# A change to a kernel

A Trainium2 kernel in Tile. Each change is traced through the code before it is run; then its result is given, and at the end why.

## The inputs

From the reference program:

~~~python
D_MODEL = 1024
BATCH = 1
SEQ = 1024
DEPTH = 1
DEC_BATCH = 8
DEC_SEQ = 16
PAST_LEN = 128
CHUNK = 64
LEFT_CHUNKS = 8
ATTN_REACH = LEFT_CHUNKS * CHUNK
N_HEADS_A = 8
HEAD_DIM_A = 64
D_A = N_HEADS_A * HEAD_DIM_A
REL_CLIP = 128
N_REL = 2 * REL_CLIP + 1
MLP_CHUNK = 128
N_GROUPS_B = 4
D_B = 512
GROUP_DIM_B = D_B // N_GROUPS_B
D_FF = ((8 * D_MODEL // 3 + 255) // 256) * 256
CONV_W = 3
N_BRANCH = 2
D_IN = 3 * D_A + 2 * D_B + N_BRANCH * D_MODEL
EPS = 1e-6
kernel_name = 'streaming_band_attn_spatial_gating_convffn'
_first_inputs = setup_inputs
_narrow_inputs = setup_inputs
~~~

The reference program's inputs, by name, type and shape:

~~~text
x_prompt: float32 [1, 1024, 1024]
x_sample: float32 [8, 16, 1024]
cache_attn_k: float32 [1, 8, 128, 8, 64]
cache_attn_v: float32 [1, 8, 128, 8, 64]
cache_ffn_conv: float32 [1, 8, 2, 2816]
c_prompt: float32 [1, 1024]
c_sample: float32 [8, 1024]
norm1_g: float32 [1, 1024]
norm2_g: float32 [1, 1024]
w_ada: float32 [1, 1024, 6144]
b_ada: float32 [1, 6144]
w_in: float32 [1, 1024, 4608]
q_norm_g: float32 [1, 64]
k_norm_g: float32 [1, 64]
rel_bias: float32 [1, 8, 257]
v_norm_g: float32 [1, 512]
w_spatial: float32 [1, 4, 128, 128]
b_spatial: float32 [1, 4, 128]
w_out_a: float32 [1, 512, 1024]
w_out_b: float32 [1, 512, 1024]
w_out: float32 [1, 1024, 1024]
w_ffn_in: float32 [1, 1024, 5632]
ffn_conv_w: float32 [1, 3, 2816]
ffn_conv_b: float32 [1, 2816]
w_ffn_out: float32 [1, 2816, 1024]
~~~

## The kernel

This version passes the check below. Parts that the changes do not touch are left out, as marked.

~~~python
from contextlib import ExitStack
from itertools import zip_longest
import concourse.bass as bass
import concourse.tile as tile
from concourse import mybir
from concourse._compat import with_exitstack
from concourse.masks import make_identity
F32 = mybir.dt.float32
F32R = mybir.dt.float32r
AF = mybir.ActivationFunctionType
ALU = mybir.AluOpType
AX = mybir.AxisListType
P = 128
D = 1024
KD = D // P
SEQ = 1024
NTP = SEQ // P
NT = NTP + 1
TOK = NT * P
CH = 384
NC = TOK // CH
QB = TOK // 4
DB, DS = 8, 16
H, DH = 8, 64
DA = H * DH
NPAIR = H // 2
NREL = 257
BAND = 640
DFF = 2816
NF = DFF // P
EPS = 1e-6
NEG = -1.0e30
@with_exitstack
def tile_layer(ctx: ExitStack, tc: tile.TileContext, io):
    nc = tc.nc
    pe, act, dve, pool, sp = nc.tensor, nc.scalar, nc.vector, nc.gpsimd, nc.sync
    ctx_h = ExitStack()
    const = ctx.enter_context(tc.tile_pool(name="const", bufs=1))
    xp = ctx.enter_context(tc.tile_pool(name="xp", bufs=1))
    wp = ctx.enter_context(tc.tile_pool(name="wp", bufs=9))
    wst = ctx.enter_context(tc.tile_pool(name="wst", bufs=5))
    slot = ctx.enter_context(tc.tile_pool(name="slot", bufs=14))
    psums = ctx.enter_context(ExitStack())
    banks = {}
    def psum_phase(mm, tp, s):
        psums.close()
        pl = psums.enter_context(tc.tile_pool(name=f"psum{mm}{tp}{s}", bufs=1, space=bass.MemoryType.PSUM))
        banks.update(pool=pl, mm=mm, tp=tp, s=s)
    psum_phase(3, 3, 1)
    dram = ctx.enter_context(tc.tile_pool(name="dram", bufs=1, space=bass.MemoryType.DRAM))
    def dap(t, off, ap):
        return bass.AP(tensor=t.tensor, offset=t.offset + off, ap=ap)
    def stile(n, name, dt=F32):
        t = slot.tile([P, 1152], dt, tag="s", name=name)
        return t[:, :n]
    def mmps(name, n=512):
        return banks["pool"].tile([P, 512], F32, tag="mm", name=name, bufs=banks["mm"])[:, :n]
    def tpps(name, n=512):
        return banks["pool"].tile([P, 512], F32, tag="tp", name=name, bufs=banks["tp"])[:, :n]
    def sps2(name):
        return banks["pool"].tile([P, 2, 512], F32, tag="s", name=name, bufs=banks["s"])
    def split(hi, lo, src, eng=None):
        act.activation(hi, src, AF.Copy)
        (eng or dve).tensor_tensor(lo, src, hi.bitcast(F32), ALU.subtract)
    def load_w(src, shape, name, eng=None):
        n = 1
        for s in shape:
            n *= s
        st = wst.tile([P, 512], F32, tag="wst", name=f"{name}s")
        dst = st[:, :n]
        if len(shape) == 2:
            dst = dst.rearrange("p (a b) -> p a b", a=shape[0])
        if len(shape) == 3:
            dst = dst.rearrange("p (c a b) -> p c a b", c=shape[0], a=shape[1])
            for i in range(shape[0]):
                sp.dma_start(dst[:, i], src[:, i])
        else:
            sp.dma_start(dst, src)
        w = wp.tile([P, 2, 512], F32R, tag="w", name=name)
        split(w[:, 0, :n], w[:, 1, :n], st[:, :n], eng)
        return w
    def mm3(ps, pairs):
        n = len(pairs)
        for i, (ah, al, bh, bl) in enumerate(pairs):
            pe.matmul(ps, lhsT=ah, rhs=bh, start=(i == 0), stop=False)
            pe.matmul(ps, lhsT=ah, rhs=bl, start=False, stop=False)
            pe.matmul(ps, lhsT=al, rhs=bh, start=False, stop=(i == n - 1))
    def mm_tok(ps, xT, w, t, n):
        c, o = divmod(t * P, CH)
        hi, lo = xT[0][c], xT[1][c]
        mm3(ps, [(hi[:, k, o:o + P], lo[:, k, o:o + P], w[k][:, 0, :n], w[k][:, 1, :n]) for k in range(len(w))])
    def mm_feat(ps, xT, w, o, c):
        hi, lo = xT[0][c], xT[1][c]
        mm3(ps, [(w[k][:, 0, o:o + P], w[k][:, 1, o:o + P], hi[:, k, :], lo[:, k, :]) for k in range(len(w))])
    def new_xT(name):
        return [[xp.tile([P, KD, CH], F32R, tag=f"x{a}{c}", name=f"{name}{a}{c}") for c in range(NC)] for a in range(2)]
    ident = const.tile([P, P], F32, name="ident")
    make_identity(nc, ident)
    mhalf = const.tile([P, 4], F32, name="mhalf")
    pool.memset(mhalf, -0.5)
    def rstd_of(ss, n, width, pl, name):
        r = pl.tile([P, n], F32, tag=f"rs{n}", name=name, bufs=3)
        pool.tensor_scalar(r, ss, 1.0 / width, EPS, ALU.mult, ALU.add)
        pool.tensor_tensor(r, r, mhalf[:, 0:n], ALU.pow)
        return r
    NPAR = 2 * KD + KD + KD + 4 * NF + 1
    parT = const.tile([P, P], F32, name="parT")
    G2 = const.tile([P, KD, 9], F32, name="G2")
    S2 = const.tile([P, KD, 9], F32, name="S2")
    ada_d = dram.tile([3, P, 512], F32, name="ada_d")
    mb_d = dram.tile([KD, P, TOK], F32, name="mb_d")
    ga_d = dram.tile([KD, P, TOK], F32, name="ga_d")
    x1_d = dram.tile([TOK, D], F32, name="x1_d")
    aT_d = [dram.tile([P, TOK], F32, name=f"aT_d{f}") for f in range(NF)]
    rel_d = dram.tile([H, 512], F32, name="rel_d")
    relx_d = dram.tile([H, P, 512], F32, name="relx_d")
    x_p = io["x_prompt"].rearrange("b s d -> (b s) d")
    x_s = io["x_sample"].rearrange("b s d -> (b s) d")
    def xrows(t):
        return x_p[t * P:(t + 1) * P, :] if t < NTP else x_s
    w_in = io["w_in"][0]
    w_ada = io["w_ada"][0]
    cond = ctx_h.enter_context(tc.tile_pool(name="cond", bufs=1))
    cT = cond.tile([P, KD, 32], F32, name="cT")
    bp = ctx_h.enter_context(tc.tile_pool(name="bp", bufs=1))
    G1 = bp.tile([P, KD, 9], F32, name="G1")
    S1 = bp.tile([P, KD, 9], F32, name="S1")
    craw = stile(D, "craw")
    parr = cond.tile([P, P], F32, name="parr")
# ... lines 130 to 132 left out
    def load_x(c):
        buf = xp.tile([P, 3, D], F32, tag=f"x{c}2", name=f"xin{c}") if c < 2 else None
        for t in range(3 * c, 3 * c + 3):
            xts[t] = stile(D, f"x{t}") if buf is None else buf[:, t - 3 * c, :]
            sp.dma_start(xts[t], xrows(t))
            little()
            yield
    small = []
    def little():
        if small:
            sp.dma_start(*small.pop(0))
    def feat_rows(t):
        return t.rearrange("o (f p) -> (o f) p", p=P)
# ... lines 146 to 148 left out
    for src, n in rowsrc:
# ... lines 150 to 153 left out
    def load_ada(q):
        for u in (0, 2, 1, 3):
            dst = stile(D, f"adaw0_{q}_{u}").rearrange("p (k n) -> p k n", k=4)
            c0 = (u // 2) * D + q * 256
            r0 = (u % 2) * 512
            sp.dma_start(dst, w_ada[r0:r0 + 512, c0:c0 + 256].rearrange("(k r) n -> r k n", k=4))
            little()
            ada_u[q, u] = dst
            yield
    def both(*gens):
        for _ in zip_longest(*gens):
            pass
    both(load_ada(0), load_x(0))
    def load_block(src, n0, n, name, nk=KD, eng=None):
        return [load_w(src[k * P:(k + 1) * P, n0:n0 + n], [n], f"{name}_{k}", eng) for k in range(nk)]
    def load_pairs(src, n0, name, nk=KD):
        w = []
        for k in range(0, nk, 2):
            t = load_w(src[k * P:(k + 2) * P, n0:n0 + 256].rearrange("(k r) n -> r k n", k=2), [2, 256], f"{name}_{k}")
            w += [t[:, :, 0:256], t[:, :, 256:512]]
        return w
# ... lines 175 to 177 left out
    ps = tpps("cps")
# ... lines 179 to 181 left out
    def normalise(xt, pl, jk, nm):
        ss = pl.tile([P, 1], F32, tag="ss", name=f"{nm}ss", bufs=4)
        act.activation(jk, xt, AF.Square, accum_out=ss)
        r = rstd_of(ss, 1, D, pl, f"{nm}r")
        dve.tensor_scalar(xt, xt, r, None, ALU.mult)
    def transpose_k(c, k, xs, nm):
        ps = tpps(f"{nm}ps{c}_{k}", CH)
        for i in range(3):
            pe.transpose(ps[:, i * P:(i + 1) * P], xs[i][:, k * P:(k + 1) * P], ident)
        return ps
    def modulate(xT, c, k, x, G, S, pl, nm, tag="modt", bufs=3):
        npr = CH if c < NC - 1 else CH - P
        t = pl.tile([P, CH], F32, tag=tag, name=f"{nm}t{c}_{k}", bufs=bufs)
        hi, lo = xT[0][c][:, k, :], xT[1][c][:, k, :]
# ... lines 196 to 221 left out
    def ada_T(sb, g):
        pst = tpps(f"adat{g}")
        for b in range(4):
            pe.transpose(pst[:, b * P:(b + 1) * P], sb[:, b * P:(b + 1) * P], ident)
        return pst.rearrange("p (b j r) -> p j b r", b=4, j=4)
    def bc9(v):
        return v.unsqueeze(2).to_broadcast([P, KD, 9])
    h1T = new_xT("h1T")
    wv = []
    NE = 5
    vbps = [mmps(f"vbps{t}") for t in range(3)]
    jps = sps2("jps").rearrange("p a b -> p (a b)")
    def mm_tok_k(ps, xT, w, t, k, n):
        c, o = divmod(t * P, CH)
        ah, al = xT[0][c][:, k, o:o + P], xT[1][c][:, k, o:o + P]
        pe.matmul(ps, lhsT=ah, rhs=w[:, 0, :n], start=(k == 0), stop=False)
        pe.matmul(ps, lhsT=ah, rhs=w[:, 1, :n], start=False, stop=False)
        pe.matmul(ps, lhsT=al, rhs=w[:, 0, :n], start=False, stop=(k == KD - 1))
    def vb_early(q, c):
        for k in (2 * q, 2 * q + 1):
            for t in range(3 * c, min(3 * c + 3, NE)):
                mm_tok_k(vbps[t], h1T, wv[k], t, k, 512)
    def load_wv(q):
        for k in (2 * q, 2 * q + 1):
            wv.append(load_w(w_in[k * P:(k + 1) * P, 2048:2560], [512], f"wv_{k}", pool))
    def ada_mm(q):
        ps = tpps(f"adaps0_{q}", P)
        for k in range(KD):
            for j in range(4):
                pe.matmul(ps[32 * j:32 * j + 32, :], lhsT=cT[:, k, :], rhs=ada_u[q, 2 * (j // 2) + k // 4][:, k % 4, (j % 2) * P:(j % 2 + 1) * P], start=(k == 0), stop=(k == KD - 1))
        return ps
    def shift_scale(q, ps):
        sb = bp.tile([P, P], F32, tag="adasb", name=f"adasb0_{q}", bufs=2)
        dve.tensor_copy(sb, ps)
        pst = tpps(f"adat0_{q}", P)
        pe.transpose(pst, sb, ident)
        pv = pst.rearrange("p (j r) -> p j r", j=4)
        qs = slice(2 * q, 2 * q + 2)
        def per_feature(v):
            return v[:, qs].unsqueeze(2).to_broadcast([P, 2, 9])
        dve.tensor_tensor(G1[:, qs, :], pv[:, 2:4, 0:9], per_feature(adab[:, KD:]), ALU.add)
        dve.tensor_tensor(G1[:, qs, :], G1[:, qs, :], per_feature(n1g), ALU.mult)
        dve.tensor_tensor(S1[:, qs, :], pv[:, 0:2, 0:9], per_feature(adab[:, 0:KD]), ALU.add)
    def modulate_q(c, q):
        for k in (2 * q, 2 * q + 1):
            modulate(h1T, c, k, xk[c][k], G1, S1, bp, "h1")
    xk = []
    ps0 = ada_mm(0)
    ps = tpps("parps")
# ... lines 271 to 278 left out
    qgc = const.tile([P, 1], F32, name="qgc")
# ... lines 280 to 334 left out
    if True:
        vg = bp.tile([P, 512], F32, name="vg")
        sp.dma_start(vg, dap(io["v_norm_g"], 0, [[0, P], [1, 512]]))
        bsp = bp.tile([P, 4, P], F32, name="bsp")
# ... lines 339 to 341 left out
        wsT = bp.tile([P, 4, P], F32, name="wsT")
        ps = tpps("wsps")
# ... lines 344 to 347 left out
        wss = bp.tile([P, 4, P], F32, name="wss")
# ... lines 349 to 352 left out
        def mix_tile(t, vn):
            ws = wsT if t < NTP else wss
            mp = tpps(f"mixps{t}")
            for g in range(4):
                pe.matmul(mp[:, g * P:(g + 1) * P], lhsT=vn[:, g * P:(g + 1) * P], rhs=ws[:, g, :], start=True, stop=True)
            for g in range(4):
                md, ms, bs = mix[g][:, t * P:(t + 1) * P], mp[:, g * P:(g + 1) * P], bsp[:, g, :]
                if t == NTP:
                    md, ms = md.rearrange("p (b s) -> p b s", b=DB), ms.rearrange("p (b s) -> p b s", b=DB)
                    bs = bsp[:, g, 0:DS].unsqueeze(1).to_broadcast([P, DB, DS])
                dve.tensor_tensor(md, ms, bs, ALU.add)
# ... lines 364 to 371 left out
        for t in range(NT):
# ... lines 373 to 377 left out
            gv = bp.tile([P, 512], F32, tag="gv", name=f"gv{t}", bufs=2)
            act.activation(gv, ps, AF.Gelu_apprx_tanh)
            vn = bp.tile([P, 512], F32, tag="vn", name=f"vn{t}", bufs=2)
            ss = bp.tile([P, 1], F32, tag="ss", name=f"vss{t}", bufs=4)
# ... lines 382 to 391 left out
        for g in range(4):
# ... lines 393 to 395 left out
            for c in range(NC):
# ... lines 397 to 399 left out
                u = bp.tile([P, 512], F32, tag="gv", name=f"u{g}_{c}", bufs=2)[:, :CH]
# ... lines 401 to 415 left out
        for blk in range(4):
# ... lines 417 to 435 left out
        for _ in ada_steps:
# ... lines 437 to 439 left out
    with tc.tile_pool(name="atp", bufs=1) as atp:
        kg = atp.tile([P, DH], F32, name="kg")
# ... lines 442 to 447 left out
        def out_rows(new, cached, t, c0, n):
            if t < NTP:
                return io[new].rearrange("o b s h d -> (o b s) (h d)")[(t - 4) * P:(t - 3) * P, c0:c0 + n]
            return io[cached].rearrange("o b s h d -> (o b s) (h d)")[:, c0:c0 + n]
# ... lines 452 to 469 left out
        def project_qk(p):
# ... lines 471 to 495 left out
            for t in range(NT):
                ps = mmps(f"qkps{p}_{t}", 2 * P)
                mm_tok(ps, h1T, w, t, 2 * P)
                qk = atp.tile([P, 2 * P], F32, tag="qk", name=f"qk{p}_{t}", bufs=3)
                act.activation(qk, ps, AF.Square)
                ss = atp.tile([P, 4], F32, tag="ss4", name=f"ss{p}_{t}", bufs=3)
# ... lines 502 to 515 left out
        def softmax_rows(s, ssum, m):
            dve.tensor_scalar(m, m, -1.0, None, ALU.mult)
            act.activation(s, s, AF.Exp, bias=m, accum_out=ssum)
            dve.reciprocal(ssum, ssum)
            dve.tensor_scalar(s, s, ssum, None, ALU.mult)
        def load_bias(p):
            bias = []
            for e in range(2):
                h = 2 * p + e
                b = atp.tile([P, BAND], F32, tag="bias", name=f"bias{h}", bufs=2)
                for i in range(2):
                    sp.dma_start(b[:, 192 * i:192 * (i + 1)], dap(rel_d, h * 512, [[0, P], [1, 192]]))
                sp.dma_start(b[:, 384:640], dap(relx_d, h * P * 512 + 254, [[511, P], [1, 256]]))
                pool.memset(b[0:64, 576:640], NEG)
                pool.memset(b[64:128, 0:64], NEG)
                bias.append(b)
            return bias
        def halves(e):
            return slice(64 * e, 64 * e + 64), slice(64 - 64 * e, 128 - 64 * e)
        qls = [atp.tile([P, 2, P], F32R, name=f"ql{i}") for i in range(2)]
        for ql in qls:
            pool.memset(ql.bitcast(F32), 0.0)
        def queries(p, t):
            qd = atp.tile([P, 2, P], F32R, tag="qd", name=f"qd{p}_{t}", bufs=2)
            ql = qls[t % 2]
            q = qf[:, t * P:(t + 1) * P]
            asked.add((p, t))
            act.activation(qd, q.unsqueeze(1).to_broadcast([P, 2, P]), AF.Copy)
            for e in range(2):
                hs, os_ = halves(e)
                pool.tensor_tensor(ql[hs, e, :], q[hs], qd[hs, e, :].bitcast(F32), ALU.subtract)
                dve.tensor_copy(qd[os_, e, :], q[hs])
            return qd, ql
        def attend(p, t, e, out):
# ... lines 550 to 556 left out
            L = min(BAND, (t + 1) * P)
# ... lines 558 to 568 left out
            s = atp.tile([P, BAND], F32, tag="sc", name=f"sc{p}_{t}_{e}", bufs=2)
            st = atp.tile([P, 4], F32, tag="st", name=f"st{p}_{t}_{e}", bufs=5)
# ... lines 571 to 573 left out
            pT = atp.tile([P, BAND], F32, tag="pT", name=f"pT{p}_{t}_{e}", bufs=3)
# ... lines 575 to 590 left out
        def sample_setup():
            qs = stile(DB * NPAIR * 32 + P, "qbd")
            bc, bn = qs[:, DB * NPAIR * 32:], atp.tile([P, DS], F32, name="bn")
# ... lines 594 to 603 left out
        def sample(b):
# ... lines 605 to 621 left out
            s = atp.tile([P, BAND], F32, tag="sc", name=f"ssc{b}", bufs=2)
            st = atp.tile([P, 4], F32, tag="st", name=f"sst{b}", bufs=5)
            dve.tensor_tensor_reduce(out=s[:, 0:P], in0=sps[:, 0, 0:P], in1=bc, scale=1.0, scalar=-3.0e38, op0=ALU.add, op1=ALU.max, accum_out=st[:, 0:1])
            pool.memset(s[:, P:2 * P], NEG)
            dve.tensor_tensor_reduce(out=s[:, P + DS * b:P + DS * (b + 1)], in0=sps[:, 1, DS * b:DS * (b + 1)], in1=bn, scale=1.0, scalar=-3.0e38, op0=ALU.add, op1=ALU.max, accum_out=st[:, 2:3])
            dve.tensor_tensor(st[:, 0:1], st[:, 0:1], st[:, 2:3], ALU.max)
            softmax_rows(s[:, :2 * P], st[:, 1:2], st[:, 0:1])
            yield
            tp2 = tpps(f"spt{b}")
            for i in range(2):
                pe.transpose(tp2[:, i * P:(i + 1) * P], s[:, i * P:(i + 1) * P], ident)
            pT = atp.tile([P, BAND], F32, tag="pT", name=f"spT{b}", bufs=3)
            act.activation(pT[:, :2 * P], tp2[:, :2 * P], AF.Copy)
            yield
            o = tpps(f"so{b}")
            for a in range(NPAIR):
                rs = slice(32 * a, 32 * a + 32)
                pe.matmul(o[rs, 0:P], lhsT=pT[:, 32 * a:32 * a + 32], rhs=ckv[:, DA + a * P:DA + (a + 1) * P], start=True, stop=False)
                pe.matmul(o[rs, 0:P], lhsT=pT[:, P + 32 * a:P + 32 * a + 32], rhs=sv[:, a * P:(a + 1) * P], start=False, stop=True)
            ob = atp.tile([P, P], F32, tag="qk", name=f"sob{b}", bufs=3)
            dve.tensor_copy(ob, o[:, 0:P])
            yield
            ot = tpps(f"sot{b}")
            pe.transpose(ot[:, 0:P], ob, ident)
            for e in range(2):
                hs = slice(64 * e, 64 * e + 64)
                dve.tensor_copy(oaS[hs, :, DS * b:DS * (b + 1)], ot[hs, 0:P].rearrange("p (a e q) -> p a e q", a=NPAIR, e=2)[:, :, e, :])
            yield
        def gate_a(blk):
            wg = load_pairs(w_in, 2560 + 256 * blk, f"wga{blk}")
            for i in range(2):
                for c in range(NC):
                    ps = mmps(f"gaps{blk}_{i}_{c}", CH)
                    mm_feat(ps, h1T, wg, i * P, c)
                    g = wst.tile([P, 512], F32, tag="wst", name=f"ga{blk}_{i}_{c}")[:, :CH]
                    act.activation(g, ps, AF.Copy)
                    sp.dma_start(ga_d[2 * blk + i, :, c * CH:(c + 1) * CH], g)
                    yield
        for _ in project_v(0):
            pass
        qf = stile(SEQ, "qf")
        sqk = stile(2 * P * NPAIR, "sqk")
        sqT = sqk[:, 0:DA].rearrange("p (a t) -> p a t", a=NPAIR)
        skT = sqk[:, DA:2 * DA].rearrange("p (a t) -> p a t", a=NPAIR)
        qks = [project_qk(p) for p in range(NPAIR)]
        for _ in range(NT):
            next(qks[0])
        gates = (x for blk in range(4) for x in gate_a(blk))
        v23 = project_v(1)
        def rest(p):
            return [(qks[p], 0.3)] * 2
        def qk(p, n=NT):
            return [(qks[p], 2.7)] * n
        def gate(n):
            return [(gates, 3.9)] * n
        v = [(v23, 2.6)] * NT
        fills = [qk(1, 2) + rest(0) + qk(1, NT - 2),
                 v[:2] + rest(1) + v[2:] + qk(2),
                 qk(3, 2) + rest(2) + qk(3, NT - 2),
                 gate(2) + rest(3) + gate(22)]
        live = []
        def step():
            for g in list(live):
                if next(g, live) is live:
                    live.remove(g)
        for p in range(NPAIR):
            out = {}
            units = [(attend(p, t, e, out), 0.4 + min(t + 1, 5) / 5) for t in range(NTP) for e in range(2)]
            if p == NPAIR - 1:
                su = [(sample(b), 0.8) for b in range(DB)]
                units = units[:4] + [u for i in range(DB) for u in (units[4 + i], su[i])] + units[4 + DB:]
            fill = fills[p]
            share = sum(f[1] for f in fill) / sum(u[1] for u in units)
            owed = 0.0
            for u, w in units:
                step()
                next(u)
                live.append(u)
                owed += w * share
                while fill and owed >= 0.5 * fill[0][1]:
                    f, w = fill.pop(0)
                    next(f)
                    owed -= w
            for f, w in fill:
                next(f)
        while live:
            step()
    def gate_rows(g, j, gp, gs):
        base = (g * P + 32 * j) * 512
        sp.dma_start(gp, dap(ada_d, base, [[0, P], [1, 512]]))
        for b in range(DB):
            sp.dma_start(gs[DS * b:DS * (b + 1), :], dap(ada_d, base + (1 + b) * 512, [[0, DS], [1, 512]]))
    psum_phase(6, 2, 0)
    oah = [[], []]
    for p in range(NPAIR):
        hi, lo = stile(TOK, f"oah{p}", F32R), stile(TOK, f"oal{p}", F32R)
        for c in range(NC):
            cs = slice(c * CH, (c + 1) * CH)
            if c < NC - 1:
                split(hi[:, cs], lo[:, cs], oaT[p][:, cs])
            else:
                split(hi[:, c * CH:SEQ], lo[:, c * CH:SEQ], oaT[p][:, c * CH:SEQ])
                split(hi[:, SEQ:], lo[:, SEQ:], oaS[:, p, :])
        oah[0].append(hi)
        oah[1].append(lo)
    mT = new_xT("mT")
    w_a = io["w_out_a"][0]
    with tc.tile_pool(name="mp", bufs=1) as mp_:
        for j in range(KD):
# ... lines 731 to 737 left out
            for c in range(NC):
                cs = slice(c * CH, (c + 1) * CH)
                ps = mmps(f"paps{j}_{c}", CH)
                mm3(ps, [(wa[k][:, 0, i * P:(i + 1) * P], wa[k][:, 1, i * P:(i + 1) * P], oah[0][k][:, cs], oah[1][k][:, cs]) for k in range(4)])
                m = mp_.tile([P, CH], F32, tag="m", name=f"m{j}_{c}", bufs=3)
                dve.tensor_tensor(m, ps, sga[:, cs], ALU.mult)
                pool.tensor_tensor(m, m, mb[:, cs], ALU.add)
                split(mT[0][c][:, j, :], mT[1][c][:, j, :], m)
    NV = 306
    def staged(name, n=512):
        return wst.tile([P, 512], F32, tag="wst", name=name)[:, :n]
    class Operands:
        def __init__(self, u):
            self.u, self.g, self.r = u, {}, {}
        def raws(self, names):
            for n in names:
                self.r[n] = stile(4 * QB, f"raw{n}{self.u}").rearrange("p (k n) -> p k n", k=4)
        def slots(self, names):
            for n in names:
                self.g[n] = [stile(4 * QB, f"op{n}{self.u}", F32R).rearrange("p (k n) -> p k n", k=4)]
        def chunks(self, c, names):
            ts = [xp.tile([P, 10, QB], F32R, tag=f"x{a}{c}", name=f"op{self.u}{a}{c}") for a in range(2)]
            for i, n in enumerate(names[:4]):
                self.g[n] = [ts[i // 2][:, 4 * (i % 2):4 * (i % 2) + 4, :]]
            self.g[names[4]] = [t[:, 8:10, :] for t in ts]
        def at(self, op, k):
            r = []
            for part in "hl":
                g = self.g[op + part]
                r.append(g[0][:, k, :] if len(g) == 1 else g[k // 2][:, k % 2, :])
            return r
        def sum(self, dst, x, y, op, a=0, b=QB):
            dve.tensor_tensor(*(self.r[n][:, :, a:b] for n in (dst, x, y)), op)
        def split(self, op, src):
            h, l, r = self.g[op + "h"], self.g[op + "l"], [self.r[src]]
            n = max(len(h), len(l))
            for i in range(n):
                hh, ll, rr = (g[i] if len(g) == n else g[0][:, 2 * i:2 * i + 2, :] for g in (h, l, r))
                act.activation(hh, rr, AF.Copy)
                dve.tensor_tensor(ll, rr, hh.bitcast(F32), ALU.subtract)
        def modulated(self, name, k, x, o, on_act=True):
            t = self.r[name][:, k % 4, o:o + x.shape[-1]]
            if on_act:
                act.activation(t, x, AF.Identity, bias=S2[:, k, 0:1], scale=G2[:, k, 0:1])
            else:
                dve.tensor_scalar(t, x, G2[:, k, 0:1], S2[:, k, 0:1], ALU.mult, ALU.add)
        def modulated_samples(self, name, h, x, o):
            t = self.r[name][:, :, o:o + P].rearrange("p k (b s) -> p k b s", b=DB)
            ks = slice(4 * h, 4 * h + 4)
            for v, src, op in ((G2, x.rearrange("p (k b s) -> p k b s", k=4, b=DB), ALU.mult), (S2, t, ALU.add)):
                dve.tensor_tensor(t, src, v[:, ks, 1:9].unsqueeze(3).to_broadcast([P, 4, DB, DS]), op)
    def x1_T(ts, k, nm):
        ps = tpps(f"h2ps{nm}_{k}", P * len(ts))
        for i, t in enumerate(ts):
            pe.transpose(ps[:, i * P:(i + 1) * P], x1[t][:, k * P:(k + 1) * P], ident)
        return ps
    opnd = [Operands(0), Operands(1)]
    RAWS = ["11", "12", "21", "22"]
    SUMS = {"S1": ("S1", "21", "22", ALU.add), "S3": ("21", "11", "21", ALU.subtract), "S2": ("11", "S1", "11", ALU.subtract), "S4": ("12", "12", "11", ALU.subtract)}
    HOME = {"A11": "11", "A12": "12", "A22": "22", "S1": "S1", "S3": "21", "S2": "11", "S4": "12"}
    def sums(o, names, a=0, b=QB):
        for n in names:
            o.sum(*SUMS[n], a, b)
    def low_slot(o, n):
        o.slots([n + "l"])
        o.split(n, HOME[n])
    def operands_0():
        o = opnd[0]
        o.raws(RAWS[:2])
        for k in range(KD):
            o.modulated(RAWS[k // 4], k, x1_T((0, 1, 2), k, "0")[:, 0:QB], 0)
        yield
        o.raws(RAWS[2:])
        o.chunks(0, ("A11h", "A11l", "A12h", "A12l", "A22h"))
        o.split("A11", "11")
        yield
        for k in range(KD):
            o.modulated(RAWS[2 + k // 4], k, x1_T((2, 3, 4), k, "1")[:, 32:32 + QB], 0)
        o.split("A12", "12")
        yield
        o.raws(["S1"])
        sums(o, ("S1", "S3", "S2"))
        o.chunks(1, ("A22l", "S1h", "S3h", "S2h", "S4h"))
        o.split("A22", "22")
        yield
        sums(o, ("S4",))
        low_slot(o, "S2")
        yield
        low_slot(o, "S1")
        low_slot(o, "S3")
        yield
        low_slot(o, "S4")
        yield
    def operands_1():
        o = opnd[1]
        o.raws(RAWS)
        for k in range(KD):
            ps = x1_T((4, 5, 6), k, "2")
            o.modulated(RAWS[k // 4], k, ps[:, 64:64 + QB], 0)
            o.modulated(RAWS[2 + k // 4], k, ps[:, 64 + QB:], 0)
        for n in ("A11", "A12"):
            o.slots((n + "h", n + "l"))
            o.split(n, HOME[n])
        yield
        o.raws(["S1"])
        for h in range(2):
            ps = tpps(f"h2psS_{h}")
            for i in range(4):
                pe.transpose(ps[:, i * P:(i + 1) * P], x1[NTP][:, (4 * h + i) * P:(4 * h + i + 1) * P], ident)
            o.modulated_samples(RAWS[2 + h], h, ps, QB - P)
        sums(o, ("S1", "S3", "S2", "S4"), QB - P, QB)
        yield
        for h in range(2):
            ps = tpps(f"h2psL_{h}")
            for i in range(4):
                k = 4 * h + i
                pe.transpose(ps[:, i * P:(i + 1) * P], x1[NTP - 1][:, k * P:(k + 1) * P], ident)
                o.modulated(RAWS[2 + h], k, ps[:, i * P:(i + 1) * P], 32, i % 2 == 0)
        sums(o, ("S1", "S3", "S2"), 0, QB - P)
        o.chunks(2, ("A22h", "A22l", "S1h", "S3h", "S2h"))
        low_slot(o, "S2")
        low_slot(o, "S1")
        sums(o, ("S4",), 0, QB - P)
        low_slot(o, "S3")
        o.split("A22", "22")
        o.slots(["S4h"])
        low_slot(o, "S4")
        yield
    g1pool = ExitStack()
    ow = g1pool.enter_context(tc.tile_pool(name="ow", bufs=1))
    g1p, g1s, junk2 = (ow.tile([P, D], F32, name=n) for n in ("g1p", "g1s", "junk2"))
    for j in range(2):
        gate_rows(1, j, g1p[:, 512 * j:512 * (j + 1)], g1s[:, 512 * j:512 * (j + 1)])
    x1 = [stile(D, f"x1_{t}") for t in range(NT)]
    w_o = io["w_out"][0]
    ops0, ops1 = operands_0(), operands_1()
    wo, cur = None, None
    done = set()
    last = NTP - 1
    for blk, t in [(0, t) for t in range(6)] + [(1, t) for t in range(NT)] + [(0, 6), (0, 8), (0, 7)]:
        if blk != cur:
            wo, cur = load_block(w_o, 512 * blk, 512, f"wo{blk}_{t}"), blk
        bs = slice(512 * blk, 512 * (blk + 1))
        xr = ow.tile([P, 512], F32, tag="xr", name=f"xr{blk}_{t}", bufs=4)
        sp.dma_start(xr, xrows(t)[:, bs])
        ps = mmps(f"mxps{blk}_{t}")
        mm_tok(ps, mT, wo, t, 512)
        gt = g1p if t < NTP else g1s
        dve.tensor_tensor(x1[t][:, bs], ps, gt[:, bs], ALU.mult)
        (pool if t < 6 else dve).tensor_tensor(x1[t][:, bs], x1[t][:, bs], xr, ALU.add)
        if t in done:
            sp.dma_start(x1_d[t * P:(t + 1) * P, :], x1[t])
            normalise(x1[t], ow, junk2, f"x1n{t}")
        done.add(t)
        if blk == 1 and t >= 2:
            next(ops0, None)
        if blk == 0 and t in (6, 8):
            next(ops1)
    g1pool.close()
    fp = ctx.enter_context(tc.tile_pool(name="fp", bufs=1))
    glast = fp.tile([P, 512], F32, name="glast")
    ccT = fp.tile([P, 3, P], F32, name="ccT")
    def vtile(name, n=QB):
        return fp.tile([P, NV], F32, tag="v", name=name, bufs=16)[:, :n]
    wfi = io["w_ffn_in"][0].rearrange("(h k p) (a n) -> h p k a n", h=2, p=P, a=2)
    wfo = io["w_ffn_out"][0]
    ccr = staged("ccr").rearrange("p (a b) -> p a b", b=P)
    pool.memset(ccr[:, 2, :], 0.0)
    ccsrc = io["cache_ffn_conv"].rearrange("o b j (f p) -> (o b j f) p", p=P)
    for i in range(3):
        n = min(P, 2 * DB * NF - i * P)
        sp.dma_start(ccr[0:n, i, :], ccsrc[i * P:i * P + n, :])
    ps = tpps("ccps")
    for i in range(3):
        pe.transpose(ps[:, i * P:(i + 1) * P], ccr[:, i, :], ident)
    dve.tensor_copy(ccT, ps[:, 0:3 * P].rearrange("p (a b) -> p a b", a=3))
    ccv = ccT.rearrange("p a b -> p (a b)")[:, 0:2 * DB * NF].rearrange("p (b j f) -> p f b j", b=DB, j=2)
    pool.memset(glast[:, 18 * NF:], 0.0)
    glv = glast[:, 0:18 * NF].rearrange("p (r f) -> p f r", f=NF)
    def up_weights(f, W):
        raw = {}
        for h in range(2):
            for a in range(2):
                t = staged(f"b{f}_{h}{a}")
                sp.dma_start(t.rearrange("p (k n) -> p k n", k=4), wfi[h, :, :, a, f * P:(f + 1) * P])
                raw[h, a] = t
        b11, b12, b21, b22 = raw[0, 0], raw[0, 1], raw[1, 0], raw[1, 1]
        def put(name, src):
            w = wp.tile([P, 2, 512], F32R, tag="w", name=f"w{name}_{f}")
            split(w[:, 0, :], w[:, 1, :], src)
            W[name] = w
        put("B11", b11)
        yield
        put("B21", b21)
        t3 = staged(f"t3_{f}")
        pool.tensor_tensor(t3, b22, b12, ALU.subtract)
        pool.tensor_tensor(b12, b12, b11, ALU.subtract)
        t1 = b12
        yield
        t2 = staged(f"t2_{f}")
        pool.tensor_tensor(t2, b22, t1, ALU.subtract)
        put("T2", t2)
        yield
        put("T1", t1)
        pool.tensor_tensor(b21, b21, t2, ALU.subtract)
        yield
        put("T3", t3)
        yield
        put("T4", b21)
        yield
        put("B22", b22)
        yield
    def product(ps, u, op, w, begin):
        n = 0
        for k in range(4):
            hi, lo = opnd[u].at(op, k)
            ks = slice(k * P, (k + 1) * P)
            for wj, x in ((0, hi), (0, lo), (1, hi)):
                pe.matmul(ps, lhsT=w[:, wj, ks], rhs=x, start=(begin and n == 0), stop=(n == 11), skip_group_check=True)
                n += 1
    halo = [None]
    def gate_rows_in(f, c, fill):
        gp = vtile(f"gp{f}_{c}", NV)
        if c == 0:
            pool.memset(gp[:, 0:2], 0.0)
        else:
            pool.tensor_copy(gp[:, 0:2], halo[0][:, QB:QB + 2])
        halo[0] = gp
        npr = min(QB, SEQ - c * QB)
        fill(gp[:, 2:2 + npr], 0, npr)
        sg = None
        if npr < QB:
            sg = gp[:, npr + 2:npr + 2 + DB * 18].rearrange("p (b s) -> p b s", b=DB)
            fill(sg[:, :, 2:18], npr, QB)
            dve.tensor_copy(sg[:, :, 0:2], ccv[:, f, :, :])
            dve.tensor_copy(glv[:, f, 0:2], gp[:, npr:npr + 2])
            dve.tensor_copy(glv[:, f, 2:18].rearrange("p (b j) -> p b j", b=DB), sg[:, :, 16:18])
        return gp, sg, npr
    def conv(f, c, gp, sg, npr):
        w0, w1, w2, bb = convw[:, 0, f:f + 1], convw[:, 1, f:f + 1], convw[:, 2, f:f + 1], convb[:, f:f + 1]
        gc = vtile(f"gc{f}_{c}")
        parts = [(gp[:, 0:npr], gp[:, 1:npr + 1], gp[:, 2:npr + 2], gc[:, :npr])]
        if sg is not None:
            parts.append((sg[:, :, 0:16], sg[:, :, 1:17], sg[:, :, 2:18], gc[:, npr:].rearrange("p (b s) -> p b s", b=DB)))
        for a0, a1, a2, g in parts:
            act.activation(g, a0, AF.Identity, bias=bb, scale=w0)
            dve.scalar_tensor_tensor(g, a1, w1, g, ALU.mult, ALU.add)
            dve.scalar_tensor_tensor(g, a2, w2, g, ALU.mult, ALU.add)
        act.activation(gc, gc, AF.Gelu_apprx_tanh)
        return gc
    def gated(f, c, gc, up):
        dve.tensor_tensor(gc, gc, up, ALU.mult)
        sp.dma_start(aT_d[f][:, c * QB:(c + 1) * QB], gc)
    def unit(f, u, W):
        ca, cb = 2 * u, 2 * u + 1
        X, Y, Z = (mmps(f"{n}{f}_{u}", QB) for n in "XYZ")
        product(X, u, "A11", W["B11"], True)
        x1c = vtile(f"x1c{f}_{u}")
        act.activation(x1c, X, AF.Copy)
        yield
        product(Y, u, "A12", W["B21"], True)
        def sum_in(dst, a, b):
            y, x = Y[:, a:b], x1c[:, a:b]
            if len(dst.shape) == 3:
                y, x = (v.rearrange("p (b s) -> p b s", b=DB) for v in (y, x))
            dve.tensor_tensor(dst, y, x, ALU.add)
        gca = conv(f, ca, *gate_rows_in(f, ca, sum_in))
        yield
        product(X, u, "S2", W["T2"], False)
        u2 = vtile(f"u2{f}_{u}")
        act.activation(u2, X, AF.Copy)
        yield
        product(Z, u, "S1", W["T1"], True)
        yield
        product(X, u, "S3", W["T3"], False)
        u3 = vtile(f"u3{f}_{u}")
        act.activation(u3, X, AF.Copy)
        upb = vtile(f"upb{f}_{u}")
        dve.tensor_tensor(upb, Z, u3, ALU.add)
        yield
        product(X, u, "A22", W["T4"], False)
        def copy_in(dst, a, b):
            src = X[:, a:b]
            if len(dst.shape) == 3:
                src = src.rearrange("p (b s) -> p b s", b=DB)
            act.activation(dst, src, AF.Copy)
        gcb = conv(f, cb, *gate_rows_in(f, cb, copy_in))
        gated(f, cb, gcb, upb)
        yield
        product(Z, u, "S4", W["B22"], False)
        dve.tensor_tensor(u2, Z, u2, ALU.add)
        gated(f, ca, gca, u2)
        yield
    def conv_rows():
        tp = tpps("glt")
        for i in range(4):
            pe.transpose(tp[:, i * P:(i + 1) * P], glast[:, i * P:(i + 1) * P], ident)
        glo = staged("glo").rearrange("p (i n) -> p i n", i=4)
        dve.tensor_copy(glo, tp.rearrange("p (i n) -> p i n", i=4))
        cp = io["o_cp"].rearrange("o b j (f p) -> (o b j f) p", p=P)
        cs_ = io["o_cs"].rearrange("o b j (f p) -> (o b j f) p", p=P)
        n0 = 2 * NF
        sp.dma_start(cp, glo[0:n0, 0, :])
        sp.dma_start(cs_[0:P - n0, :], glo[n0:P, 0, :])
        for i in range(1, 4):
            n = min(P, 18 * NF - i * P)
            sp.dma_start(cs_[i * P - n0:i * P - n0 + n, :], glo[0:n, i, :])
    def down_steps():
        for g in range(3):
            ts = range(3 * g, 3 * g + 3)
            acc, ops = {}, {}
            def weights(f):
                a = load_w(aT_d[f][:, g * CH:(g + 1) * CH], [CH], f"a{g}_{f}")
                w = [load_w(wfo[f * P:(f + 1) * P, hf * 512:(hf + 1) * 512], [512], f"wfo{g}_{f}_{hf}") for hf in range(2)]
                ops[f] = a, w
            def step(f, t, hf):
                a, w = ops[f]
                o = slice((t - 3 * g) * P, (t - 3 * g + 1) * P)
                if f == 0:
                    acc[t, hf] = mmps(f"fops{t}_{hf}")
                for i, (x, y) in enumerate(((0, 0), (0, 1), (1, 0))):
                    pe.matmul(acc[t, hf], lhsT=a[:, x, o], rhs=w[hf][:, y, :], start=(f == 0 and i == 0), stop=(f == NF - 1 and i == 2))
            weights(0)
            for f in range(NF - 2):
                if f:
                    weights(f)
                for t in ts:
                    for hf in range(2):
                        step(f, t, hf)
                        if g == 0 and f == 0:
                            yield
                if g == 0 and f == 0:
                    conv_rows()
                    g2p, g2s = stile(D, "g2p"), stile(D, "g2s")
                    for j in range(2):
                        gate_rows(2, 2 + j, g2p[:, 512 * j:512 * (j + 1)], g2s[:, 512 * j:512 * (j + 1)])
            for f in (NF - 2, NF - 1):
                weights(f)
            for t in ts:
                xr = stile(D, f"x1r{t}")
                sp.dma_start(xr, x1_d[t * P:(t + 1) * P, :])
                y = stile(D, f"y{t}")
                gt = g2p if t < NTP else g2s
                dst = io["o_yp"].rearrange("b s d -> (b s) d")[t * P:(t + 1) * P, :] if t < NTP else io["o_ys"].rearrange("b s d -> (b s) d")
                for hf in range(2):
                    for f in (NF - 2, NF - 1):
                        step(f, t, hf)
                    hs = slice(512 * hf, 512 * (hf + 1))
                    dve.tensor_tensor(y[:, hs], acc[t, hf], gt[:, hs], ALU.mult)
                    dve.tensor_tensor(y[:, hs], y[:, hs], xr[:, hs], ALU.add)
                    sp.dma_start(dst[:, hs], y[:, hs])
    W = [{} for _ in range(NF)]
    ws = [up_weights(f, W[f]) for f in range(NF)]
    for _ in ws[0]:
        pass
    prev = None
    for f in range(NF):
        nxt = ws[f + 1] if f + 1 < NF else iter(())
        for u in range(2):
            g = unit(f, u, W[f])
            for i in range(5):
                next(g)
                if prev is not None and i < 2:
                    next(prev)
                if (f, u, i) == (0, 0, 2):
                    for _ in ops1:
                        pass
                if u == 1 or i >= 3:
                    next(nxt, None)
                if (f, u) == (NF - 1, 1) and i >= 2:
                    next(down)
            prev = g
        if f == NF - 2:
            down = down_steps()
    for _ in range(2):
        next(prev)
        next(down)
    for _ in down:
        pass
_INS = ["x_prompt", "x_sample", "cache_attn_k", "cache_attn_v", "cache_ffn_conv", "c_prompt", "c_sample",
        "norm1_g", "norm2_g", "w_ada", "b_ada", "w_in", "q_norm_g", "k_norm_g", "rel_bias", "v_norm_g",
        "w_spatial", "b_spatial", "w_out_a", "w_out_b", "w_out", "w_ffn_in", "ffn_conv_w", "ffn_conv_b", "w_ffn_out"]
_OUTS = [("o_yp", (1, 1024, 1024)), ("o_ys", (8, 16, 1024)), ("o_kp", (1, 1, 512, 8, 64)), ("o_vp", (1, 1, 512, 8, 64)),
         ("o_cp", (1, 1, 2, 2816)), ("o_ks", (1, 8, 16, 8, 64)), ("o_vs", (1, 8, 16, 8, 64)),
         ("o_spv", (1, 8, 16, 4, 128)), ("o_cs", (1, 8, 2, 2816))]
def kernel(**inputs):
    import numpy as _np
    import concourse.bacc as _bacc
    from concourse.bass_utils import run_bass_kernel_spmd as _run
    nc = _bacc.Bacc("TRN2", target_bir_lowering=False, num_devices=1)
    arrays, io = {}, {}
    for name in _INS:
        a = _np.ascontiguousarray(inputs[name])
        arrays[f"in_{name}_dram"] = a
        io[name] = nc.dram_tensor(f"in_{name}_dram", a.shape, mybir.dt.from_np(a.dtype), kind="ExternalInput").ap()
    for name, shape in _OUTS:
        io[name] = nc.dram_tensor(f"{name}_dram", shape, F32, kind="ExternalOutput").ap()
    with tile.TileContext(nc, schedule_with_timeline_sim=True) as tc:
        tile_layer(tc, io)
    r = _run(nc, [arrays], core_ids=[0])
    return tuple(r.results[0][f"{name}_dram"] for name, _ in _OUTS)
~~~

## The check

Each version is built for the chip and then run in the instruction-level simulator with its race detector on. The run must end, and the outputs must be finite and agree with the reference within bounds. A version can fail by a data race, a semaphore race, a deadlock, NaN or inf, wrong values, a read of memory that it has not written, or a refusal by the build. The simulator fills memory that was never written with NaN and refuses most reads of bytes that still belong to an earlier tile. Tile gives a tile its slot at its first write; tiles of one tag take their slots in the order in which the code first writes them, while other ready work may be reordered; a deadlock over slots is found when the kernel is built.

## Change 1, to the kernel above

~~~diff
--- before.py
+++ after.py
@@ -801,65 +801,75 @@
     def low_slot(o, n):
         o.slots([n + "l"])
         o.split(n, HOME[n])
-    def operands_0():
+    def transposed(tag, t, h):
+        ps = tpps(f"h2ps{tag}_{h}")
+        for i in range(4):
+            pe.transpose(ps[:, i * P:(i + 1) * P], x1[t][:, (4 * h + i) * P:(4 * h + i + 1) * P], ident)
+        return ps
+    def between():
         o = opnd[0]
+        yield 2, 0.0
         o.raws(RAWS[:2])
         for k in range(KD):
             o.modulated(RAWS[k // 4], k, x1_T((0, 1, 2), k, "0")[:, 0:QB], 0)
-        yield
+            yield 2, 0.65
         o.raws(RAWS[2:])
         o.chunks(0, ("A11h", "A11l", "A12h", "A12l", "A22h"))
         o.split("A11", "11")
-        yield
+        yield 2, 1.4
+        o.split("A12", "12")
+        yield 4, 1.4
         for k in range(KD):
             o.modulated(RAWS[2 + k // 4], k, x1_T((2, 3, 4), k, "1")[:, 32:32 + QB], 0)
-        o.split("A12", "12")
-        yield
+            yield 4, 0.65
         o.raws(["S1"])
-        sums(o, ("S1", "S3", "S2"))
+        for n in ("S1", "S3", "S2", "S4"):
+            sums(o, (n,))
+            yield 4, 1.4
+        yield 5, 0.0
         o.chunks(1, ("A22l", "S1h", "S3h", "S2h", "S4h"))
         o.split("A22", "22")
-        yield
-        sums(o, ("S4",))
-        low_slot(o, "S2")
-        yield
-        low_slot(o, "S1")
-        low_slot(o, "S3")
-        yield
-        low_slot(o, "S4")
-        yield
-    def operands_1():
+        yield 5, 1.4
+        for n in ("S2", "S1", "S3", "S4"):
+            low_slot(o, n)
+            yield 6, 1.4
         o = opnd[1]
         o.raws(RAWS)
         for k in range(KD):
             ps = x1_T((4, 5, 6), k, "2")
             o.modulated(RAWS[k // 4], k, ps[:, 64:64 + QB], 0)
             o.modulated(RAWS[2 + k // 4], k, ps[:, 64 + QB:], 0)
+            yield 6, 0.95
         for n in ("A11", "A12"):
             o.slots((n + "h", n + "l"))
             o.split(n, HOME[n])
-        yield
+            yield 8, 1.4
         o.raws(["S1"])
         for h in range(2):
-            ps = tpps(f"h2psS_{h}")
+            o.modulated_samples(RAWS[2 + h], h, transposed("S", NTP, h), QB - P)
+            yield 8, 1.4
+        sums(o, ("S1", "S3"), QB - P, QB)
+        yield 8, 1.4
+        sums(o, ("S2", "S4"), QB - P, QB)
+        yield 8, 1.4
+    def last_tile():
+        o = opnd[1]
+        for h in range(2):
+            ps = transposed("L", last, h)
             for i in range(4):
-                pe.transpose(ps[:, i * P:(i + 1) * P], x1[NTP][:, (4 * h + i) * P:(4 * h + i + 1) * P], ident)
-            o.modulated_samples(RAWS[2 + h], h, ps, QB - P)
-        sums(o, ("S1", "S3", "S2", "S4"), QB - P, QB)
-        yield
-        for h in range(2):
-            ps = tpps(f"h2psL_{h}")
-            for i in range(4):
-                k = 4 * h + i
-                pe.transpose(ps[:, i * P:(i + 1) * P], x1[NTP - 1][:, k * P:(k + 1) * P], ident)
-                o.modulated(RAWS[2 + h], k, ps[:, i * P:(i + 1) * P], 32, i % 2 == 0)
+                o.modulated(RAWS[2 + h], 4 * h + i, ps[:, i * P:(i + 1) * P], 32, i % 2 == 0)
+        yield
         sums(o, ("S1", "S3", "S2"), 0, QB - P)
         o.chunks(2, ("A22h", "A22l", "S1h", "S3h", "S2h"))
         low_slot(o, "S2")
+        yield
         low_slot(o, "S1")
+        yield
         sums(o, ("S4",), 0, QB - P)
         low_slot(o, "S3")
+        yield
         o.split("A22", "22")
+        yield
         o.slots(["S4h"])
         low_slot(o, "S4")
         yield
@@ -870,36 +880,114 @@
         gate_rows(1, j, g1p[:, 512 * j:512 * (j + 1)], g1s[:, 512 * j:512 * (j + 1)])
     x1 = [stile(D, f"x1_{t}") for t in range(NT)]
     w_o = io["w_out"][0]
-    ops0, ops1 = operands_0(), operands_1()
-    wo, cur = None, None
-    done = set()
+    wfi = io["w_ffn_in"][0].rearrange("(h k p) (a n) -> h p k a n", h=2, p=P, a=2)
+    def up_weights(f, W):
+        raw = {}
+        for h in range(2):
+            for a in range(2):
+                t = staged(f"b{f}_{h}{a}")
+                sp.dma_start(t.rearrange("p (k n) -> p k n", k=4), wfi[h, :, :, a, f * P:(f + 1) * P])
+                raw[h, a] = t
+        b11, b12, b21, b22 = raw[0, 0], raw[0, 1], raw[1, 0], raw[1, 1]
+        def put(name, src):
+            w = wp.tile([P, 2, 512], F32R, tag="w", name=f"w{name}_{f}")
+            split(w[:, 0, :], w[:, 1, :], src)
+            W[name] = w
+        put("B11", b11)
+        yield
+        put("B21", b21)
+        t3 = staged(f"t3_{f}")
+        pool.tensor_tensor(t3, b22, b12, ALU.subtract)
+        pool.tensor_tensor(b12, b12, b11, ALU.subtract)
+        t1 = b12
+        yield
+        t2 = staged(f"t2_{f}")
+        pool.tensor_tensor(t2, b22, t1, ALU.subtract)
+        put("T2", t2)
+        yield
+        put("T1", t1)
+        pool.tensor_tensor(b21, b21, t2, ALU.subtract)
+        yield
+        put("T3", t3)
+        yield
+        put("T4", b21)
+        yield
+        put("B22", b22)
+        yield
+    W = [{} for _ in range(NF)]
+    ws = [up_weights(f, W[f]) for f in range(NF)]
     last = NTP - 1
-    for blk, t in [(0, t) for t in range(6)] + [(1, t) for t in range(NT)] + [(0, 6), (0, 8), (0, 7)]:
-        if blk != cur:
-            wo, cur = load_block(w_o, 512 * blk, 512, f"wo{blk}_{t}"), blk
-        bs = slice(512 * blk, 512 * (blk + 1))
-        xr = ow.tile([P, 512], F32, tag="xr", name=f"xr{blk}_{t}", bufs=4)
-        sp.dma_start(xr, xrows(t)[:, bs])
-        ps = mmps(f"mxps{blk}_{t}")
-        mm_tok(ps, mT, wo, t, 512)
-        gt = g1p if t < NTP else g1s
-        dve.tensor_tensor(x1[t][:, bs], ps, gt[:, bs], ALU.mult)
-        (pool if t < 6 else dve).tensor_tensor(x1[t][:, bs], x1[t][:, bs], xr, ALU.add)
-        if t in done:
-            sp.dma_start(x1_d[t * P:(t + 1) * P, :], x1[t])
-            normalise(x1[t], ow, junk2, f"x1n{t}")
-        done.add(t)
-        if blk == 1 and t >= 2:
-            next(ops0, None)
-        if blk == 0 and t in (6, 8):
-            next(ops1)
+    by_hand = ctx.enter_context(ExitStack())
+    by_hand.enter_context(tc.manual_schedule(engines={pe.engine, act.engine, dve.engine}))
+    passes = [(0, range(5)), (1, range(NT)), (0, (5, 6, 8, 7))]
+    def wo_tiles(blk, i, wo):
+        for k in range(KD):
+            wo.append(load_w(w_o[k * P:(k + 1) * P, 512 * blk:512 * (blk + 1)], [512], f"wo{i}_{k}"))
+            yield
+    halves_of = {}
+    scaled_at = {}
+    later = []
+    step_n, credit, need = 0, 0.0, None
+    fill = between()
+    need, cost = next(fill)
+    def scale_tile(t, ss):
+        r = rstd_of(ss, 1, D, ow, f"x1n{t}r")
+        later.append((step_n + 3, lambda: dve.tensor_scalar(x1[t], x1[t], r, None, ALU.mult)))
+        scaled_at[t] = step_n + 6
+    def square_tile(t):
+        ss = ow.tile([P, 1], F32, tag="ss", name=f"x1n{t}ss", bufs=4)
+        act.activation(junk2, x1[t], AF.Square, accum_out=ss)
+        later.append((step_n + 1, lambda: scale_tile(t, ss)))
+    def do_later():
+        for e in [e for e in later if e[0] <= step_n]:
+            later.remove(e)
+            e[1]()
+    wos = [[] for _ in passes]
+    loads = [wo_tiles(blk, i, wos[i]) for i, (blk, _) in enumerate(passes)] + [ws[0]]
+    for _ in loads[0]:
+        pass
+    for i, (blk, tiles) in enumerate(passes):
+        for t in tiles:
+            bs = slice(512 * blk, 512 * (blk + 1))
+            xr = ow.tile([P, 512], F32, tag="xr", name=f"xr{blk}_{t}", bufs=4)
+            sp.dma_start(xr, xrows(t)[:, bs])
+            ps = mmps(f"mxps{blk}_{t}")
+            c, o = divmod(t * P, CH)
+            hi, lo = mT[0][c], mT[1][c]
+            for k in range(KD):
+                w = wos[i][k]
+                for n, (a, b) in enumerate(((hi, 0), (hi, 1), (lo, 0))):
+                    pe.matmul(ps, lhsT=a[:, k, o:o + P], rhs=w[:, b, :], start=(k == n == 0), stop=(k == KD - 1 and n == 2))
+                step_n += 1
+                credit = min(credit + 0.68, 0.7)
+                if t == tiles[-1]:
+                    next(loads[i + 1], None)
+                    credit -= 0.68
+                do_later()
+                while credit > 0 and need is not None and scaled_at.get(need, 1 << 20) <= step_n:
+                    need, cost = next(fill, (None, 0))
+                    credit -= cost
+            gt = g1p if t < NTP else g1s
+            dve.tensor_tensor(x1[t][:, bs], ps, gt[:, bs], ALU.mult)
+            (pool if i < 2 else dve).tensor_tensor(x1[t][:, bs], x1[t][:, bs], xr, ALU.add)
+            credit -= 0.7
+            if t in halves_of:
+                sp.dma_start(x1_d[t * P:(t + 1) * P, :], x1[t])
+                later.append((step_n + (2 if i < 2 else 1), lambda t=t: square_tile(t)))
+            halves_of[t] = True
+    for _ in fill:
+        pass
+    while later:
+        step_n += 1
+        do_later()
+    for _ in ws[0]:
+        pass
     g1pool.close()
     fp = ctx.enter_context(tc.tile_pool(name="fp", bufs=1))
     glast = fp.tile([P, 512], F32, name="glast")
     ccT = fp.tile([P, 3, P], F32, name="ccT")
     def vtile(name, n=QB):
         return fp.tile([P, NV], F32, tag="v", name=name, bufs=16)[:, :n]
-    wfi = io["w_ffn_in"][0].rearrange("(h k p) (a n) -> h p k a n", h=2, p=P, a=2)
     wfo = io["w_ffn_out"][0]
     ccr = staged("ccr").rearrange("p (a b) -> p a b", b=P)
     pool.memset(ccr[:, 2, :], 0.0)
@@ -914,39 +1002,6 @@
     ccv = ccT.rearrange("p a b -> p (a b)")[:, 0:2 * DB * NF].rearrange("p (b j f) -> p f b j", b=DB, j=2)
     pool.memset(glast[:, 18 * NF:], 0.0)
     glv = glast[:, 0:18 * NF].rearrange("p (r f) -> p f r", f=NF)
-    def up_weights(f, W):
-        raw = {}
-        for h in range(2):
-            for a in range(2):
-                t = staged(f"b{f}_{h}{a}")
-                sp.dma_start(t.rearrange("p (k n) -> p k n", k=4), wfi[h, :, :, a, f * P:(f + 1) * P])
-                raw[h, a] = t
-        b11, b12, b21, b22 = raw[0, 0], raw[0, 1], raw[1, 0], raw[1, 1]
-        def put(name, src):
-            w = wp.tile([P, 2, 512], F32R, tag="w", name=f"w{name}_{f}")
-            split(w[:, 0, :], w[:, 1, :], src)
-            W[name] = w
-        put("B11", b11)
-        yield
-        put("B21", b21)
-        t3 = staged(f"t3_{f}")
-        pool.tensor_tensor(t3, b22, b12, ALU.subtract)
-        pool.tensor_tensor(b12, b12, b11, ALU.subtract)
-        t1 = b12
-        yield
-        t2 = staged(f"t2_{f}")
-        pool.tensor_tensor(t2, b22, t1, ALU.subtract)
-        put("T2", t2)
-        yield
-        put("T1", t1)
-        pool.tensor_tensor(b21, b21, t2, ALU.subtract)
-        yield
-        put("T3", t3)
-        yield
-        put("T4", b21)
-        yield
-        put("B22", b22)
-        yield
     def product(ps, u, op, w, begin):
         n = 0
         for k in range(4):
@@ -1086,11 +1141,8 @@
                     dve.tensor_tensor(y[:, hs], acc[t, hf], gt[:, hs], ALU.mult)
                     dve.tensor_tensor(y[:, hs], y[:, hs], xr[:, hs], ALU.add)
                     sp.dma_start(dst[:, hs], y[:, hs])
-    W = [{} for _ in range(NF)]
-    ws = [up_weights(f, W[f]) for f in range(NF)]
-    for _ in ws[0]:
-        pass
     prev = None
+    late = last_tile()
     for f in range(NF):
         nxt = ws[f + 1] if f + 1 < NF else iter(())
         for u in range(2):
@@ -1099,14 +1151,15 @@
                 next(g)
                 if prev is not None and i < 2:
                     next(prev)
-                if (f, u, i) == (0, 0, 2):
-                    for _ in ops1:
-                        pass
+                if f == 0 and (u, i) >= (0, 1):
+                    next(late, None)
                 if u == 1 or i >= 3:
                     next(nxt, None)
                 if (f, u) == (NF - 1, 1) and i >= 2:
                     next(down)
             prev = g
+        if f == 0:
+            by_hand.close()
         if f == NF - 2:
             down = down_steps()
     for _ in range(2):
~~~

### Trace

1. The hunks, in order.
 - `operands_0` and `operands_1` become one generator, `between()`. It yields (needed tile, cost) and uses tag "s" slots, the `x{a}{c}` chunks and the "tp" banks. `last_tile()` takes what followed for tile 7.
 - `up_weights`, `W`, `ws` and `wfi` move up, using tags "wst" (5) and "w" (9).
 - `tc.manual_schedule(engines={pe.engine, act.engine, dve.engine})` is entered before the w_out passes.
 - The pass order becomes tiles 0-4; 0-8; 5,6,8,7. Matmuls are emitted per k, and square, rstd and scale are deferred through `later`.
 - In the FFN loop `late` is stepped once per step from (u,i) = (0,1). `by_hand.close()` comes after f == 0.

2. Are the x1 tiles complete before `between()` transposes them? `scaled_at[t]` is set only in `scale_tile`, as step_n + 6. The multiply by `r` is queued at step_n + 3. Tile 2 is finished in pass 1, so the transposes of 0,1,2 (need 2) follow the multiply. Transposes of 2,3,4 sit behind `yield 4`, and 4,5,6 behind `yield 6`. Tile 8 finishes before tile 7's eight k steps: square at +1, rstd at +2, multiply at +5. It is therefore scaled before the final `for _ in fill`. Tile 7 is scaled in `while later`, ahead of `last_tile()`. The reads all follow their writers.

3. Can the chunk tiles be first written while mT still has later readers in the written order? `chunks(0)` is written by `o.split("A11", "11")`, after pass 1 emitted tiles 0, 1, 2. `chunks(1)` sits behind `yield 5, 0.0`, and tile 5's second half is in pass 2. Chunk 2 comes in `last_tile`, after all passes. No reader is left behind a writer.

4. Weight slots. Eight wo tiles plus B11 of f=0 make 9 "w" slots. `next(loads[i + 1], None)` follows the three matmuls of step k, so the k=1 load can reuse wo_0. For ws[1], two puts occur at u=0 i=3,4: 7 + 2 = 9. The next is at u=1 i=0, after `product(X, u, "A11", W["B11"], True)` has been emitted for the last time. It fits in written order. In "wst", b12, b21, b22, t3 and t2 are 5 once b11 has been split. That fits too.

5. Tag "s" for operand set 0, with 14 slots. x1 holds 9; raws 11, 12, 21, 22 and S1 make 14 at most, ignoring x1[0] and x1[1], which are free already. `o.split("A22", "22")` and the S1 sum end raw 22. S2l, S1l, S3l and S4l follow. After this, 4 low tiles persist, because opnd[0] is used for every f. No blockage.

6. Tag "s" for operand set 1, in `between()`. x1[0..3] are done. Before the x1_T(4,5,6) transposes: x1[4..8] (5) + 4 lows + 4 raws = 13. After them x1[7], x1[8] + 4 + 4 = 10. `o.slots((n + "h", n + "l"))` for A11 and A12 gives 14. Raw S1 is first written by `sums(o, ("S1", "S3"), QB - P, QB)`, after both halves of x1[8] have been transposed. x1[8]'s slot serves it, and the count is again 14: x1[7], 4 lows, 4 A tiles, 5 raws.

7. Tag "s" in `last_tile()`. Step (0,0,1) transposes x1[7], ending it: 13 held. Step (0,0,2) runs the sums S1, S3, S2, then `low_slot(o, "S2")`: S2l takes the 14th slot. Step (0,0,3) runs `low_slot(o, "S1")`, whose `dve.tensor_tensor(ll, rr, hh.bitcast(F32), ALU.subtract)` is the first write of S1l and needs a fifteenth. Is any of the 14 finished by then?
 - Set 0's S2l, S1l, S3l, S4l: read by `product` for all 22 f.
 - Set 1's A11h, A11l, A12h, A12l: read at u = 1 of every f.
 - Raw 22: read later by `o.split("A22", "22")`.
 - Raw 21 holds S3: read later by `low_slot(o, "S3")`.
 - Raw 12: read and written by sum S4.
 - Raw S1: the source of this very instruction.
 - S2l: just made and persistent.
 - Raw 11: `"S4": ("12", "12", "11", ALU.subtract)` reads it in `sums(o, ("S4",), 0, QB - P)`, one step later.
 So nothing is free. The tile that could be freed soonest is raw 11, and its last reader is a DVE instruction written after the blocked DVE instruction.

8. How did the earlier version get through with the same order S2l, S1l, sum S4, S3l? There the scheduler may reorder other ready work. Sum S4 needs no slot and its inputs are ready, so it can run ahead of the S1l write and free raw 11. The count of 15 in written order is thus compatible with a passing build.

9. Is that escape still open? The new context names `dve.engine` and is entered before the passes. It is closed only by `if f == 0: by_hand.close()`, after both units of f=0, whereas S1l comes at u=0, i=3. A schedule made by hand for DVE means its instructions keep written order. The S1l write then waits for raw 11's release, which waits for sum S4, which stands behind the S1l write on DVE. The cycle contains no DMA or Pool work that could break it. What the context does inside is not printed, but its name, its engine list and the hand-placed steps around it leave little other meaning.

10. Could another slot have been spare? The persistent total at the end is 4 + 9 (A11h/l, A12h/l, S1l, S2l, S3l, S4h, S4l) = 13 of 14. `g2p`, `x1r` and `y` come much later and are not yet written. Earlier tenants (oah, oal) have their last reads in the "mp" loop. A spare would require x1[7] to be counted twice, and it is not: it was released to give S2l its slot.

11. PSUM and the remaining places. `x1_T` and `transposed` use "tp" with 2 banks, each evacuated straight after by ACT or DVE in written order. mm has 6 banks, with X, Y, Z three per unit. Matmul groups start with `k == n == 0`. `g1pool.close()` comes after the last use of junk2. Nothing here fails earlier.

12. Weighing. Data order, chunk reuse and weight rings hold. The S1l slot wait in `last_tile()` against the fixed DVE order is a cycle on every schedule that keeps the written order, and it would be found when the kernel is built. The forecast is a deadlock over the "s" slots. The remaining doubt is whether the manual context still lets DVE pass a blocked write.

Verdict before the run: it deadlocks (chance of passing: 9 in 100).

### Result

The version deadlocked.

~~~text
DeadlockException: Deadlock detected!
Tile t2_1_9597 (needed by I-9598, InstTensorTensor from kernel.py::905) is waiting for a slot of tag 'wst' of pool 'wst' (bufs=5); all of that tag's slots are held by b1_00_9519, b1_01_9521, b1_10_9523, b1_11_9525, t3_1_9553.
Tile opS1l1_9516 (needed by I-9518, InstTensorTensor from kernel.py::777) is waiting for a slot of tag 's' of pool 'slot' (bufs=14); all of that tag's slots are held by opA11h1_9375, opA11l1_9376, opA12h1_9379, opA12l1_9380, opS1l0_9238, opS2l0_9219, opS2l1_9499, opS3l0_9315, opS4l0_9318, raw111_9323, raw121_9324, raw211_9325, raw221_9326, rawS11_9383.
If the tiles on a line above must be live at the same time, raise bufs= for their tag or give some of them another tag.
  line 1188, in kernel: with tile.TileContext(nc, schedule_with_timeline_sim=True) as tc:
~~~

## Trying a fix

Step 7 found it, with step 9 closing the escape: opS1l1 is the fifteenth tile of tag 's', and raw111 waits for sum S4 behind it. The t2_1 line follows: b1_00's B11 split also stands later on DVE. Sum S4 must precede S1l.

~~~diff
--- before.py
+++ after.py
@@ -860,5 +860,5 @@
                 o.modulated(RAWS[2 + h], 4 * h + i, ps[:, i * P:(i + 1) * P], 32, i % 2 == 0)
         yield
-        sums(o, ("S1", "S3", "S2"), 0, QB - P)
+        sums(o, ("S1", "S3", "S2", "S4"), 0, QB - P)
         o.chunks(2, ("A22h", "A22l", "S1h", "S3h", "S2h"))
         low_slot(o, "S2")
@@ -866,5 +866,4 @@
         low_slot(o, "S1")
         yield
-        sums(o, ("S4",), 0, QB - P)
         low_slot(o, "S3")
         yield
~~~

S4 overwrites only raw 12, already split for A12, so its value stands. Raw 11 ends with the S2 split and gives S1l its slot; raw S1 serves S3l, raw 21 and raw 22 serve S4h and S4l, never above 14. B11 of f=1 can then split, freeing b1_00 for t2_1. The weight ring stays at nine. What remains is a later fault in the hand-ordered stretch or when its context closes mid-loop. Chance of passing: 86 in 100.

The patched version passed the check.

The pass confirms that the order of sum S4 was the fault: the same 14 slots now suffice, and the "wst" line is gone with no edit of its own. It cures the fault and keeps the manual schedule whole. What it gives up is small: S4's first columns are now written two steps earlier, in the step that splits S2. No other printed place needs the same move. The patched version was not run on a chip.

## Why change 1 failed

The deciding rule is this: on an engine kept in written order, a write that needs a slot must not, when no other slot of its tag can come free, stand ahead of the last use of the tile that holds the slot, nor ahead of work that this last use waits for. It follows from the code and from slots being given at first write. Before the change, free scheduling protected these lines, since a ready instruction that needs no slot could pass the one that waited.

On a chip. The build stops while the instructions are being ordered, so no program exists and nothing reaches a chip.

The trace in hindsight. Steps 7 and 9 decided it, and step 8 explained why the earlier kernel passed. Step 9 rested on a reading of a name, since the inside of `manual_schedule` is not printed. The deadlock, and the patched version, which differs only in where S4 is written, support the reading that DVE keeps written order there. Step 4 found that "wst" fits at 5 "once b11 has been split". In the failing run that condition was not met, and the trace did not follow this second stall. The pass also bears out steps 2, 3 and 11 as far as the simulator goes.

To carry over. When an engine is moved from free scheduling to written order, recount each full tag at every first write on that engine. Check that the last use of the tile in the slot to be reused does not stand behind that write on the engine, nor wait for work that does, even where the same order passed before.
